# A change to a kernel

A Trainium2 kernel in Tile. Each change is traced through the code before it is run; then its result is given, and at the end why.

## The inputs

From the reference program:

~~~python
D_MODEL = 2048
BATCH = 1
SEQ = 256
DEPTH = 2
MEM_LEN = 256
EPS = 1e-6
ROPE_THETA = 10000.0
POOL_WINDOWS = (2, 4, 8, 16)
POOL_GROUPS = len(POOL_WINDOWS)
POOL_GC = D_MODEL // POOL_GROUPS
N_HEADS = 16
HEAD_DIM = D_MODEL // N_HEADS
IDX_HEADS = 16
IDX_DIM = 64
TOPK_MAX = 256
Q_BLOCK = 128
X_HEADS = 4
X_HEAD_DIM = 128
FFN_HIDDEN = ((8 * D_MODEL + 3 * 256 - 1) // (3 * 256)) * 256
ATTN_SPLITS = (N_HEADS * HEAD_DIM, HEAD_DIM, HEAD_DIM, IDX_HEADS * IDX_DIM, IDX_DIM, IDX_HEADS)
ATTN_IN = sum(ATTN_SPLITS)
N_POOL_LAYERS = (DEPTH + 1) // 2
N_ATTN_LAYERS = DEPTH // 2
HEAD_DIM_2 = 64
HALF_DIM = HEAD_DIM_2 // 2
N_MIXERS = 4
N_HEADS_PER_MIXER = 8
MIX_WIDTH = N_MIXERS * N_HEADS_PER_MIXER * HEAD_DIM_2
IN_COLS = 4 * MIX_WIDTH + N_HEADS_PER_MIXER
N_QK_NORMED = 3
RMS_EPS = 1e-6
DILATED_SEGMENTS = ((128, 1), (512, 4), (2048, 16))
MOBA_BLOCK = 256
MOBA_TOPK = 3
MOBA_Q_CHUNK = 64
NEG = -1e30
SCALE = HEAD_DIM_2 ** -0.5
_drawn_inputs = setup_inputs
def setup_inputs(seed=0):
    out = dict(first_inputs(seed))
    for name, value in second_inputs(seed + 1).items():
        if name != "x":
            out[name + "_2"] = value
    return out
def setup_inputs(seed=0):
    import zlib
    import numpy as np
    out = dict(_drawn_inputs(seed))
    spreads = {}
    factors = {'norm_xattn': 7.207,
     'norm_memory': 5.672,
     'norm_gain_2': 4.979,
     'q_norm_gain_2': 8.0,
     'k_norm_gain_2': 8.0}
    for name, (base, spread) in spreads.items():
        noise = np.random.default_rng([zlib.crc32(name.encode()), seed]).standard_normal(out[name].shape)
        drawn = base * np.exp(spread * noise) if base else spread * noise
        out[name] = jnp.asarray(drawn.astype(out[name].dtype))
    for name, factor in factors.items():
        out[name] = (out[name] * factor).astype(out[name].dtype)
    return out
~~~

## The kernel

This version passes the check below. Parts that the changes do not touch are left out, as marked.

~~~python
from contextlib import ExitStack
import numpy as np
import concourse.bacc as bacc
import concourse.bass as bass
import concourse.tile as tile
from concourse import mybir
from concourse.bass_utils import run_bass_kernel_spmd
F32 = mybir.dt.float32
F32R = mybir.dt.float32r
I32 = mybir.dt.int32
AF = mybir.ActivationFunctionType
OP = mybir.AluOpType
AX = mybir.AxisListType
S = 256
D = 2048
KC = 16
# ... lines 17 to 20 left out
RAW_BUFS, HL_BUFS = 4, 4
STAGES = ("pool", "x0", "f0", "dsa", "x1", "f1", "b0", "b1")
G_MIX, G_XA, G_FFN, G_MEM, G_FIN, G_2, G_PS = 0, 2, 4, 6, 7, 8, 10
C_ID, C_COLS, N_C1 = 0, 1, 2
C_CAUS, N_CD = 0, 3
# ... lines 26 to 28 left out
def _plan():
    p = []
    st = set(STAGES)
# ... lines 32 to 44 left out
    def ffn(i):
        h = 0
        for n in HB_PARTS:
            for j in range(h, h + n):
                p.append((("fg", i, j), 2048))
                p.append((("fu", i, j), 2048))
            for m in range(16):
                p.append((("fo", i, h, m), n * 128))
            h += n
    def dsa():
        p.append((("dki",), 1280))
        for j in range(8):
            p.append((("dqi", j), 2048))
        p.append((("dk",), 2048))
        p.append((("dv",), 2048))
        for j in range(16):
            p.append((("dq", j), 2048))
        for part in range(2):
            for j in range(8):
                p.append((("do", part, j), 2048))
    def blk(i):
        for j in range(16):
            p.append((("bg", i, j), 2048))
        p.append((("bf", i), 128))
        for m in (0, 2, 1, 3):
            for k in ("bq", "bk", "bv"):
                for j in range(4):
                    p.append(((k, i, m, j), 2048))
        for m in range(16):
            p.append((("bo", i, m), 12 * 128))
        for j in range(4):
            p.append((("bo2", i, j), 2048))
# ... lines 77 to 80 left out
    if "pool" in st:
        for g in range(4):
            p.append((("pw", g), 2048))
    if "x0" in st:
        xatt(0)
    if "f0" in st:
        ffn(0)
    if "dsa" in st:
        dsa()
    if "x1" in st:
        xatt(1)
    if "f1" in st:
        ffn(1)
    if "b0" in st:
        blk(0)
    if "b1" in st:
        blk(1)
    return p
class Net:
    def __init__(self, ctx, tc, A):
# ... lines 101 to 113 stand in the diff
            return A["w_" + k][key[1], key[2]]
        if k == "pw":
            return A["w_pw"][key[1]]
        if k == "fg":
            return A["w_fi"][key[1], key[2]]
        if k == "fu":
            return A["w_fi"][key[1], 44 + key[2]]
        if k == "fo":
            _, i, h, m = key
            n = dict(zip((0, 16, 32), HB_PARTS))[h]
            return A["w_fo"][i, m][:, h * 128:(h + n) * 128]
        if k in ("dki", "dk", "dv"):
            return A["w_" + k]
        if k in ("dqi", "dq"):
            return A["w_" + k][key[1]]
        if k == "do":
            return A["w_do"][key[1], key[2]]
        if k == "bg":
            return A["w_bg"][key[1], key[2]]
        if k == "bf":
            return A["w_bf"][key[1]]
        if k in ("bv", "bq", "bk"):
            return A["w_" + k][key[1], key[2], key[3]]
        if k == "bo":
            return A["w_bo"][key[1], key[2]]
        if k == "bo2":
            return A["w_bo2"][key[1], key[2]]
        raise KeyError(key)
    def _dma_to(self, n):
        while self.nd < min(n, len(self.plan)):
            key, o, f = self.plan[self.nd]
            t = self.wpool.tile([128, TF], F32, name="wraw", bufs=RAW_BUFS)
            self.nc.sync.dma_start(t[:, :f], self._wap(key)[:, o:o + f])
            self.raw[self.nd] = t
            self.nd += 1
# ... lines 149 to 170 stand in the diff
        return (*self.curt, o % tf)
    BUFS = {"t": 8, "fs2": 2, "P": 4, "PT": 3, "sq2": 4, "ny": 4, "rx": 4, "rot": 1, "QK": 3, "V2": 2}
    def tmp(self, tag="t", shape=(128, 256), dt=F32):
        pool = self.tpool if tag == "t" or shape[-1] <= 16 else self.ph
        return pool.tile(list(shape), dt, name=tag, tag=tag, bufs=self.BUFS.get(tag, 3))
# ... lines 176 to 185 stand in the diff
            except StopIteration:
                self.gens.remove(g)
        if self.feed is not None:
            self.feed()
    def drain(self):
        while self.gens:
            self.tick()
# ... lines 193 to 198 stand in the diff
            hi, lo, o = self.w(key, off + i * 128)
            nc.tensor.matmul(ps, hi[:, o:o + 128], x, start=(i == 0), stop=False, skip_group_check=True)
            nc.tensor.matmul(ps[:, 256:512], lo[:, o:o + 128], x[:, 0:256], start=False,
# ... lines 202 to 207 stand in the diff
        for i, x in enumerate(xs):
            hi, lo, o = self.w(key, off + i * 128)
            p = ps[:, 0:256]
            nc.tensor.matmul(p, hi[:, o:o + 128], x[:, 0:256], start=(first and i == 0), stop=False)
            nc.tensor.matmul(p, hi[:, o:o + 128], x[:, 256:512], start=False, stop=False)
# ... lines 213 to 218 stand in the diff
            nc.tensor.matmul(ps[0:n, :], hi[:, o:o + n], x, start=(i == 0), stop=False, skip_group_check=True)
            nc.tensor.matmul(ps[0:n, 256:512], lo[:, o:o + n], x[:, 0:256], start=False,
# ... lines 221 to 226 stand in the diff
            wh, wl = hi[:, o:o + n], lo[:, o:o + n]
            for b in range(2):
                xh, xl = x[:, b * 128:b * 128 + 128], x[:, 256 + b * 128:256 + b * 128 + 128]
# ... lines 230 to 235 stand in the diff
        else:
            self.evq.append(fn)
            try:
                next(self.stat)
            except StopIteration:
                self.stat = None
# ... lines 242 to 244 left out
    def summed(self, ps, n=128):
        nc = self.nc
        b = self.tmp()
        nc.scalar.activation(b[0:n], ps[0:n, 256:512], AF.Copy)
        t = self.tmp()
        nc.vector.tensor_add(t[0:n], ps[0:n, 0:256], b[0:n])
        return t[0:n]
    def scaled(self, ps, R, out, n=128):
        self.nc.gpsimd.tensor_tensor(out, self.summed(ps, n), R[0:n], op=OP.mult)
    def unit(self, key, xs, fn):
# ... lines 255 to 269 stand in the diff
        if fast:
            nc.scalar.activation(q, src, AF.Square)
        else:
            nc.gpsimd.tensor_tensor(q, src, src, op=OP.mult)
        if not first:
            nc.gpsimd.tensor_tensor(acc, acc, q, op=OP.add)
    def rsqrt(self, y, v, n):
        nc = self.nc
        h = self.tmp("rsh", (128, n))
        i = self.tmp("rsi", (128, n), I32)
        t = self.tmp("rst", (128, n))
        nc.vector.tensor_scalar(h, v, -0.5, None, op0=OP.mult)
        nc.vector.tensor_scalar(i, v.bitcast(I32), 1, None, op0=OP.arith_shift_right)
        nc.vector.tensor_scalar(y.bitcast(I32), i, -1.0, float(0x5F3759DF), op0=OP.mult, op1=OP.add)
        for _ in range(4):
            nc.vector.tensor_mul(t, y, y)
            nc.vector.tensor_mul(t, t, h)
            nc.vector.scalar_tensor_tensor(y, t, 1.5, y, op0=OP.add, op1=OP.mult)
# ... lines 288 to 293 left out
    def bcast(self, out, r):
# ... lines 295 to 299 left out
        nc.scalar.activation(out, p[:, 0:256], AF.Copy)
    def norm_gen(self, acc, Rn, Rb):
        p = self.rowsum(acc)
        v = self.tmp("rsv", (128, 2))
        self.nc.vector.tensor_scalar(v, p, 1.0 / D, EPS, op0=OP.mult, op1=OP.add)
        self.rsqrt(Rn, v, 2)
        yield
        self.bcast(Rb, Rn)
    def norm2_gen(self, acc, acc2, Rn, Rb, X1b):
# ... lines 309 to 313 left out
        nc.vector.tensor_scalar(v, p, 1.0 / D, EPS, op0=OP.mult, op1=OP.add)
        self.rsqrt(r1, v, 2)
        p = self.rowsum(acc2)
# ... lines 317 to 319 left out
        nc.vector.tensor_scalar(v, v, 1.0, EPS, op0=OP.mult, op1=OP.add)
        self.rsqrt(r2, v, 2)
        nc.vector.tensor_mul(Rn, r1, r2)
        yield
        self.bcast(Rb, Rn)
        self.bcast(X1b, r1)
    def gain(self, n, c):
        return self.gains[:, n * 16 + c:n * 16 + c + 1]
    def prep(self, nxt, m, fast=False):
        if nxt is None:
            return
        x = self.XT[:, m, :]
        if nxt == "out":
            if m % 4 == 3:
# ... lines 334 to 352 stand in the diff
            self.stat = self.norm2_gen(self.acc, self.acc2, self.Rn, self.Rb, self.X1b)
        else:
            self.stat = self.norm_gen(self.acc, self.Rn, self.Rb)
    def resid(self, ps, m, nxt):
        nc = self.nc
# ... lines 358 to 360 left out
        self.prep(nxt, m)
    def resid_m(self, ps, m, nxt):
        x = self.XT[:, m, :]
        self.nc.vector.tensor_add(x, ps[:, 0:256], x)
        self.prep(nxt, m, True)
    QB = ((0, 128), (128, 384))
    def scores(self, fill, mask=None, maskr=None):
        nc = self.nc
        s = self.ps("s")
        P = self.tmp("P", (128, 384))
        fill(s)
        src = s
        if mask is not None:
            nc.vector.tensor_add(P, s[:, 0:384], mask)
            src = P
        nm = self.tmp("nm", (128, 2))
        sums = self.tmp("sums", (128, 2))
        for b, (lo, hi) in enumerate(self.QB):
            nc.vector.tensor_reduce(nm[:, b:b + 1], src[:, lo:hi], axis=AX.X, op=OP.max, negate=True)
            nc.scalar.activation(P[:, lo:hi], src[:, lo:hi], AF.Exp, bias=nm[:, b:b + 1], scale=1.0,
                                 accum_out=sums[:, b:b + 1])
        return P, sums
    def normed(self, ps):
        nc = self.nc
        P, sums = ps
        rec = self.tmp("rec", (128, 2))
        nc.vector.reciprocal(rec, sums)
        for b, (lo, hi) in enumerate(self.QB):
            nc.vector.tensor_scalar(P[:, lo:hi], P[:, lo:hi], rec[:, b:b + 1], None, op0=OP.mult)
        return P
    def turned(self, P):
        nc = self.nc
        pt = self.ps("t")
        for c in (0, 128, 256):
            nc.tensor.transpose(pt[:, c:c + 128], P[:, c:c + 128], self.ident())
        PT = self.tmp("PT", (128, 384))
        nc.scalar.activation(PT, pt[:, 0:384], AF.Copy)
        return PT
    def weighted(self, outs, Vs, PTs):
        nc = self.nc
        for o, V, PT in zip(outs, Vs, PTs):
            nc.tensor.matmul(o, V(0), PT[:, 0:256], start=True, stop=False, skip_group_check=True)
        for o, V, PT in zip(outs, Vs, PTs):
            nc.tensor.matmul(o[:, 128:256], V(1), PT[:, 256:384], start=False, stop=True, skip_group_check=True)
    def pair_gen(self, fills, Vs, outs, done, mask=None):
        a = self.scores(fills[0], mask)
        yield
        P0 = self.normed(a)
        a = self.scores(fills[1], mask)
        yield
        T0 = self.turned(P0)
        P1 = self.normed(a)
        yield
        T1 = self.turned(P1)
        yield
        o = outs()
        self.weighted(o, Vs, (T0, T1))
        done(o)
    def mem_prep(self, mload):
# ... lines 420 to 433 stand in the diff
        nc = self.nc
        KT = self.kvp[i].tile([128, 4, 256], F32, name=f"KT{i}")
        self.KT[i] = KT
        def ev(ps, j):
            nc.vector.scalar_tensor_tensor(KT[:, j, :], self.summed(ps), 128.0 ** -0.5, self.Mb, op0=OP.mult,
                                           op1=OP.mult)
        for j in range(4):
            self.unit(("xk", i, j), self.M, lambda ps, j=j: ev(ps, j))
    def kv_v(self, i, stat=None):
# ... lines 443 to 446 left out
        for j in range(4):
            self.mm_n(pp, ("xv", i, j), self.M[4 * j:4 * j + 4], 512, j == 0, j == 3)
            if stat is not None and j >= 2:
                next(stat, None)
            self.tick()
        for b in range(2):
            nc.vector.tensor_scalar(VN[:, b, :], pp[b], self.Mn[:, b:b + 1], None, op0=OP.mult)
    def pool_gen(self, pm):
# ... lines 455 to 462 stand in the diff
        yield
        for g in range(4):
            win = 2 << g
            for hf in range(2):
                c0 = 4 * g + 2 * hf
                h = cur = pm.tile([128, 2, 272], F32, name="pc", tag="pc", bufs=4)
                nc.vector.memset(cur[:, :, 0:16], 0.0)
                nc.gpsimd.tensor_tensor(cur[:, :, 16:272], self.XT[:, c0:c0 + 2, :],
                                        self.Rb[:, None, :].to_broadcast([128, 2, 256]), op=OP.mult)
# ... lines 472 to 476 left out
                while sh < win:
                    nx = pm.tile([128, 2, 272], F32, name="pc", tag="pc", bufs=4)
                    if 2 * sh < win:
                        nc.vector.memset(nx[:, :, 0:16], 0.0)
                    nc.vector.tensor_add(nx[:, :, 16:272], cur[:, :, 16:272], cur[:, :, 16 - sh:272 - sh])
                    cur = nx
                    sh *= 2
                d = pm.tile([128, 2, 256], F32, name="pd", tag="pd", bufs=1)
                nc.vector.tensor_mul(d, cur[:, :, 16:272], cnt[:, g:g + 1, :].to_broadcast([128, 2, 256]))
# ... lines 486 to 492 stand in the diff
            for c in range(4):
                m = 4 * g + c
                ps = self.mm_m(("pw", g), c * 512, self.X[4 * g:4 * g + 4])
                x = self.XT[:, m, :]
                self.nc.vector.scalar_tensor_tensor(x, ps[:, 0:256], self.gain(G_PS, m), x, op0=OP.mult,
                                                    op1=OP.add)
            for c in range(4):
                self.prep(nxt, 4 * g + c, True)
# ... lines 501 to 506 stand in the diff
                             start=True, stop=True)
        nm = self.tmp("nm", (128, 2))
        nc.vector.tensor_reduce(nm, s.rearrange("p (b k) -> p b k", b=2), axis=AX.X, op=OP.max, negate=True)
        P = self.tmp("P", (128, 512))
        sums = self.tmp("sums", (128, 2))
        for b in range(2):
            nc.scalar.activation(P[:, b * 256:b * 256 + 256], s[:, b * 256:b * 256 + 256], AF.Exp,
                                 bias=nm[:, b:b + 1], scale=1.0, accum_out=sums[:, b:b + 1])
        rec = self.tmp("rec", (128, 2))
        nc.vector.reciprocal(rec, sums)
        for b in range(2):
            nc.vector.tensor_scalar(P[:, b * 256:b * 256 + 256], P[:, b * 256:b * 256 + 256],
                                    rec[:, b:b + 1], None, op0=OP.mult)
        yield
        pt = self.ps("t")
        for b in range(2):
            for k in range(2):
                nc.tensor.transpose(pt[:, k * 256 + b * 128:k * 256 + b * 128 + 128],
                                    P[:, b * 256 + k * 128:b * 256 + k * 128 + 128], self.ident())
        PT = self.tmp("PT", (128, 512))
        nc.scalar.activation(PT, pt, AF.Copy)
        yield
        o = self.ps("o")[:, 0:256]
# ... lines 530 to 538 stand in the diff
            self.kv_k(i)
        self.O = [None] * 4
        self.softmax_tables()
# ... lines 542 to 555 stand in the diff
        h0 = 0
        for n in HB_PARTS:
            H = [None] * n
            for j in range(n):
                st = {}
                def ev_g(ps, st=st):
                    g = self.tmp()
                    nc.gpsimd.tensor_tensor(g, self.summed(ps), self.Rb, op=OP.mult)
                    sg = self.tmp()
                    nc.scalar.activation(sg, g, AF.Silu)
                    s2 = self.tmp("fs2")
                    nc.gpsimd.tensor_tensor(s2, sg, self.Rb, op=OP.mult)
                    st["s"] = s2
                def ev_u(ps, st=st, j=j, H=H):
                    h = self.tmp()
                    nc.vector.tensor_mul(h, self.summed(ps), st["s"])
                    H[j] = self.hb(j)
                    self.split(H[j], h)
# ... lines 574 to 587 stand in the diff
        parts, rest = [], two_pi
        for _ in range(3):
            q = 2.0 ** (7 - np.floor(np.log2(rest)))
            parts.append(float(np.floor(rest * q) / q))
            rest -= parts[-1]
        parts.append(float(np.float32(rest)))
        magic = 1.5 * 2 ** 23
        pi_below = float(np.nextafter(np.float32(np.pi), np.float32(0)))
        for name, col in (("a", 0), ("i", 1)):
            inv = self.cst[:, C_COLS * 128 + 2 * col:C_COLS * 128 + 2 * col + 1]
            sgn = self.cst[:, C_COLS * 128 + 2 * col + 1:C_COLS * 128 + 2 * col + 2]
            ang = self.tmp()
            nc.vector.tensor_scalar(ang, pf, inv, None, op0=OP.mult)
            k = self.tmp()
            nc.vector.tensor_scalar(k, ang, float(1.0 / two_pi), magic, op0=OP.mult, op1=OP.add)
# ... lines 603 to 610 stand in the diff
            nc.vector.tensor_scalar(sn, sn, sgn, None, op0=OP.mult)
            b = self.tmp()
            nc.vector.tensor_scalar(b, ang, -1.0, None, op0=OP.mult)
            nc.vector.tensor_tensor(b, b, ang, op=OP.min)
# ... lines 615 to 620 stand in the diff
            nc.sync.dma_start(rot[a:a + half], x[a + half:a + 2 * half])
            nc.sync.dma_start(rot[a + half:a + 2 * half], x[a:a + half])
        yield
        c = x.shape[1]
        cb, sb = (t[0:n, None, :].to_broadcast([n, c, 256]) for t in (cs, sn))
        nc.gpsimd.tensor_tensor(x, x, cb, op=OP.mult)
        nc.vector.tensor_tensor(rot, rot, sb, op=OP.mult)
        yield
        nc.vector.tensor_add(x, x, rot)
        if then:
            then()
    def dsa(self, nxt):
# ... lines 633 to 641 stand in the diff
        QI = dp.tile([128, 8, 256], F32, name="QI")
        WI = dp.tile([128, 2, 16], F32, name="WI")
        VT = dp.tile([128, 256], F32, name="VT")
        VA = dp.tile([128, 2, 128], F32, name="VA")
        MASK = dp.tile([128, 384], F32R, name="MASK")
        QA, O = [None] * 16, [None] * 16
        st = {"qi": 0}
        ready = []
        ps = self.mm_few(("dki",), 80)
        def ev_ki(ps):
            self.scaled(ps, self.Rb, KW[:, 0, :], 80)
# ... lines 653 to 655 left out
            def gen():
# ... lines 657 to 661 left out
                yield
                yield from self.rope_gen(KW[0:64, 0:1, :], KW[0:64, 1:2, :], 32, *self.ropes["i"], then, 64)
            self.gens.append(gen())
        self.after(lambda: ev_ki(ps))
        self.tick()
        def ev_qi(ps, j):
            self.scaled(ps, self.Rb, QI[:, j, :])
            if j % 4 == 3:
# ... lines 670 to 672 left out
                self.gens.append(self.rope_gen(QI[:, j - 3:j + 1, :], rot, 32, *self.ropes["i"], then))
        for j in range(8):
            self.unit(("dqi", j), self.X, lambda ps, j=j: ev_qi(ps, j))
            if j == 5:
                self.gens.append(self.index_gen(st, QI, KI, WI, MASK, cd))
        def ev_k(ps):
            self.scaled(ps, self.Rb, KA[:, 0, :])
            def then():
                nc.vector.tensor_scalar(KA[:, 0, :], KA[:, 0, :], 128.0 ** -0.5, None, op0=OP.mult)
            self.gens.append(self.rope_gen(KA[:, 0:1, :], KA[:, 1:2, :], 64, *self.ropes["a"], then))
        self.unit(("dk",), self.X, ev_k)
        def ev_v(ps):
            self.scaled(ps, self.Rb, VT)
# ... lines 686 to 692 left out
            self.gens.append(gen())
        self.unit(("dv",), self.X, ev_v)
        def heads_gen(h):
# ... lines 696 to 707 left out
            yield
            P = [self.normed(x) for x in a]
            yield
            T = [self.turned(x) for x in P]
            yield
# ... lines 713 to 715 left out
            for r in range(2):
                O[h + r] = self.hb(h + r)
                self.split(O[h + r], o[:, r * 256:r * 256 + 256])
        def feed():
            if st.get("mask") and ready and st["next"] + 1 in ready:
                self.gens.append(heads_gen(st["next"]))
# ... lines 722 to 724 left out
        def ev_q(ps, j):
            self.scaled(ps, self.Rb, QA[j][:, 0, :])
            self.gens.append(self.rope_gen(QA[j][:, 0:1, :], QA[j][:, 1:2, :], 64, *self.ropes["a"],
                                           lambda: ready.append(j)))
        for j in range(16):
            QA[j] = self.big.tile([128, 2, 256], F32, name=f"qa{j}", tag=f"hb{j}", bufs=1)
            self.unit(("dq", j), self.X, lambda ps, j=j: ev_q(ps, j))
            if j == 0:
                self.softmax_tables()
        while O[7] is None:
            self.tick()
        for part in range(2):
            if part:
# ... lines 738 to 743 stand in the diff
                    self.resid(ps, 2 * t + c, nxt if part else None)
                self.tick()
    def index_gen(self, st, QI, KI, WI, MASK, cd):
        nc = self.nc
        acc = self.ph.tile([128, 384], F32, name="iacc")
        nc.vector.tensor_copy(acc, cd)
        h = 0
        while h < 16:
            if st["qi"] * 8 <= h:
                yield
                continue
            rels = []
            for r in range(2):
# ... lines 757 to 761 left out
                rel = self.tmp("P", (128, 384))
                nc.scalar.activation(rel, s[:, 0:384], AF.Relu)
                rels.append(rel)
            yield
            for r in range(2):
                for b, (lo, hi) in enumerate(self.QB):
                    nc.vector.scalar_tensor_tensor(acc[:, lo:hi], rels[r][:, lo:hi], WI[:, b, h + r:h + r + 1],
                                                   acc[:, lo:hi], op0=OP.mult, op1=OP.add)
            h += 2
        for r in range(8):
            for b, (lo, hi) in enumerate(self.QB):
                m8 = self.tmp("m8", (128, 8))
                nc.vector.max(m8, acc[:, lo:hi])
                nc.vector.match_replace(acc[:, lo:hi], m8, acc[:, lo:hi], -3e38)
            if r % 3 == 2:
                yield
        nc.vector.tensor_scalar(acc, acc, -2e38, NEG, op0=OP.is_gt, op1=OP.mult)
        nc.vector.tensor_add(MASK, acc, cd)
        st["mask"] = True
    def hn_gen(self, x, gain, put):
# ... lines 782 to 784 left out
        yield
# ... lines 786 to 788 left out
        nc.scalar.activation(y, p, AF.Ln, scale=1.0 / 64, bias=self.eps)
        nc.scalar.activation(y, y, AF.Exp, scale=-0.5)
# ... lines 791 to 802 left out
        ps = self.mm_few(("bf", i), 8)
# ... lines 804 to 808 left out
        nc.scalar.activation(l, l, AF.Exp, scale=-1.0)
# ... lines 810 to 816 left out
    def block2(self, i, nxt):
        nc = self.nc
        bp = self.ph
        first = self.fin
# ... lines 821 to 872 left out
        for m in (0, 2, 1, 3):
# ... lines 874 to 879 left out
            def forget_rows(qk, T=T):
                t = T[qk] = bp.tile([128, 8, 256], F32, name=("QF", "KF")[qk], tag="QK", bufs=3)
                cum_b = self.cum[64:72, None, :].to_broadcast([8, 8, 256])
                lo, hi = ((64, 96), (96, 64))[qk]
# ... lines 884 to 889 left out
            def pairs_ready(m=m, T=T, V=V):
                for j in range(4):
                    pairs.append(lambda j=j: pair(m, j, T[0], T[1], V))
            def ev(ps, qk, j, m=m, T=T, left=left, roped=roped, V=V):
                if m == 1:
                    if qk == 0:
                        nc.vector.scalar_tensor_tensor(T[0][:, j, :], self.summed(ps), 0.125, self.Rb,
                                                       op0=OP.mult, op1=OP.mult)
                    else:
                        self.scaled(ps, self.Rb, T[1][:, j, :])
                    return
                x = rx[:, j, :] if m == 3 else T[qk][:, j, :]
                self.scaled(ps, self.Rb, x)
# ... lines 903 to 907 left out
                def put(gain, y):
                    if m == 3:
                        for r in range(2):
                            sl = slice(64 * r, 64 * r + 64)
                            nc.vector.scalar_tensor_tensor(T[qk][0:64, 2 * j + r, :], x[sl], gain[sl], y[sl],
                                                           op0=OP.mult, op1=OP.mult)
                    else:
                        nc.vector.scalar_tensor_tensor(x, x, gain, y, op0=OP.mult, op1=OP.mult)
                        left[qk] -= 1
                        if left[qk] == 0:
                            rot = self.tmp("rot", (128, 4, 256))
                            self.gens.append(self.rope_gen(T[qk], rot, 32, self.c2(C_COS, 2), self.c2(C_SIN, 2),
                                                           roped_one))
                self.gens.append(self.hn_gen(x, self.hg[:, g:g + 1], put))
            for qk in range(2):
                if m == 3:
                    forget_rows(qk)
                for j in range(4):
                    self.unit(("bq" if qk == 0 else "bk", i, m, j), self.X, lambda ps, qk=qk, j=j: ev(ps, qk, j))
            pp = [self.ps("mm"), self.ps("mm")]
            for j in range(4):
                self.mm_n(pp, ("bv", i, m, j), self.X[4 * j:4 * j + 4], 512, j == 0, j == 3)
                self.tick()
            nc.vector.tensor_scalar(V[:, 0, :], pp[0], self.Rn[:, 0:1], None, op0=OP.mult)
            nc.scalar.activation(V[:, 1, :], pp[1], AF.Copy, scale=self.Rn[:, 1:2])
            if m in (1, 3):
# ... lines 934 to 945 stand in the diff
        nc = self.nc
        zs, ls = [], []
        def score(r):
            q, k = qks[r]
            z = self.ps("st"[r])
# ... lines 951 to 956 left out
            a = self.tmp("P", (128, 384))
            nc.scalar.activation(a, z[:, 0:384], AF.Abs)
            nc.scalar.activation(a, a, AF.Exp, scale=-1.0)
            nc.scalar.activation(a, a, AF.Ln, bias=1.0)
            zs.append(z)
            ls.append(a)
        def logs(r):
            nc.vector.scalar_tensor_tensor(ls[r], zs[r][:, 0:384], 0.0, ls[r], op0=OP.max, op1=OP.add)
        def weights(r):
# ... lines 966 to 972 left out
            PT = self.tmp("PT", (128, 384))
            nc.scalar.activation(PT, z[:, 0:384], AF.Exp)
            return PT
        score(0)
        yield
        logs(0)
        score(1)
        yield
        T0 = weights(0)
        logs(1)
        yield
        T1 = weights(1)
        yield
# ... lines 986 to 988 left out
    def run(self):
        nc, tc, ctx, A = self.nc, self.tc, self.ctx, self.A
        st = STAGES
        ctx.enter_context(tc.manual_schedule())
        cp = ctx.enter_context(tc.tile_pool(name="const", bufs=1))
        self.stats = ctx.enter_context(tc.tile_pool(name="stats", bufs=1))
        self.tpool = ctx.enter_context(tc.tile_pool(name="tmp", bufs=2))
        self.psum = ctx.enter_context(tc.tile_pool(name="ps", bufs=1, space=bass.MemoryType.PSUM))
        self.wpool = ctx.enter_context(tc.tile_pool(name="w", bufs=1))
        self.big = big = ctx.enter_context(tc.tile_pool(name="big", bufs=1))
        self.XT = big.tile([128, KC, S], F32, name="XT")
        XOP = big.tile([128, KC, 512], F32R, name="XOP")
        self.X = [XOP[:, c, :] for c in range(KC)]
# ... lines 1002 to 1006 left out
        self.gfin2 = cp.tile([128, 16], F32, name="gfin2")
# ... lines 1008 to 1010 left out
        self.acc2 = cp.tile([128, 256], F32, name="acc2")
        nc.sync.dma_start(self.gains, A["gains"])
# ... lines 1013 to 1015 left out
        first = {"pool": "stat", "x0": G_XA, "f0": G_FFN, "dsa": G_MIX + 1, "x1": G_XA + 1, "f1": G_FFN + 1,
                 "b0": "fin", "b1": G_2 + 1}
        def begin():
            nc.sync.dma_start(self.cst, A["consts"])
            nc.sync.dma_start(self.hg, A["hgain"])
            nc.sync.dma_start(self.fbias, A["fbias"])
            nc.scalar.activation(self.identr, self.ident(), AF.Copy)
            nc.vector.tensor_scalar(self.hg[:, 0::2], self.hg[:, 0::2], 0.125, None, op0=OP.mult)
            nc.vector.tensor_mul(self.gfin2, self.gains[:, G_FIN * 16:G_FIN * 16 + 16],
# ... lines 1025 to 1032 stand in the diff
        def phase(name):
            return tc.tile_pool(name=name, bufs=1)
        with phase("b1") as self.b1:
            self.KT, self.VN = {}, {}
            with ExitStack() as c0:
                self.kvp = [c0.enter_context(phase("kv0")), self.b1]
                if "x0" in st or "x1" in st:
                    with phase("mload") as mload:
                        self.mem_prep(mload)
                begin()
                with phase("poolmix") as pm:
                    if "pool" in st:
                        self.gens.append(self.pool_gen(pm))
                    if "x0" in st:
                        self.kv_v(0, self.norm_gen(self.macc, self.Mn, self.Mb))
                        self.kv_k(0)
                        self.kv_k(1)
                    elif "x1" in st:
                        for _ in self.norm_gen(self.macc, self.Mn, self.Mb):
                            pass
                    self.drain()
                    if "pool" in st:
                        self.pool_mix(nxt("pool"))
# ... lines 1056 to 1067 stand in the diff
            if "f1" in st:
                with phase("ff1") as self.ph:
                    self.ffn(1, nxt("f1"))
        if "b0" in st or "b1" in st:
            with phase("b2") as self.ph:
                self.cst2 = self.ph.tile([128, N_C2 * 128], F32, name="cst2")
                nc.sync.dma_start(self.cst2, A["consts2"])
                self.stickr = self.ph.tile([128, 128], F32R, name="stickr")
                self.diagr = self.ph.tile([128, 128], F32R, name="diagr")
                m = self.tmp()
                nc.sync.dma_start(m, A["masks"])
                nc.scalar.activation(self.stickr, m[:, 0:128], AF.Copy)
                nc.scalar.activation(self.diagr, m[:, 128:256], AF.Copy)
                self.fin = "b0" in st
                if "b0" in st:
                    self.block2(0, nxt("b0"))
                if "b1" in st:
                    self.block2(1, nxt("b1"))
def _consts():
# ... lines 1087 to 1099 left out
    mult = ((dist >= 0) & (dist <= 128)) * 1 + ((dist >= 0) & (dist % 4 == 0)) + ((dist >= 0) & (dist % 16 == 0))
# ... lines 1101 to 1103 left out
    return {
        "consts": blocks(N_C1, a=(C_ID, np.eye(128)), b=(C_COLS, cols)),
        "constd": blocks(N_CD, a=(C_CAUS, caus), b=(C_CAUS + 2, caus)),
        "consts2": blocks(
# ... lines 1108 to 1110 left out
            g=(C_COS, np.cos(ang)), h=(C_SIN, np.sin(ang) * sgn[:, None])),
# ... lines 1112 to 1115 left out
def _cols(w, lo=0, hi=None):
# ... lines 1117 to 1170 left out
def _build(arrays):
    nc = bacc.Bacc("TRN2", target_bir_lowering=False, num_devices=1)
    A = {n: nc.dram_tensor(f"in_{n}_dram", v.shape, mybir.dt.from_np(v.dtype), kind="ExternalInput").ap()
         for n, v in arrays.items()}
    A["out"] = nc.dram_tensor("out_0_dram", (128, KC, S), F32, kind="ExternalOutput").ap()
# ... lines 1176 to 1186 left out
~~~

## The check

Each version is built for the chip and then run in the instruction-level simulator with its race detector on. The run must end, and the outputs must be finite and agree with the reference within bounds. A version can fail by a data race, a semaphore race, a deadlock, NaN or inf, wrong values, a read of memory that it has not written, or a refusal by the build. The simulator fills memory that was never written with NaN and refuses most reads of bytes that still belong to an earlier tile. Tile gives a tile its slot at its first write; tiles of one tag take their slots in the order in which the code first writes them, while other ready work may be reordered; a deadlock over slots is found when the kernel is built.

## Change 1, to the kernel above

~~~diff
--- before.py
+++ after.py
@@ -101,13 +101,14 @@
         self.tc, self.nc, self.A = tc, tc.nc, A
         self.ctx = ctx
         self.plan = [(key, o, min(_tf(key), f - o)) for key, f in _plan() for o in range(0, f, _tf(key))]
-        self.nd = self.ns = self.nx = 0
+        self.nd = self.ns = self.nl = self.nx = 0
         self.raw, self.hl = {}, {}
         self.cur = None
         self.gens = []
         self.evq = []
         self.stat = None
         self.feed = None
+        self.late, self.soon = [], []
     def _wap(self, key):
         k, A = key[0], self.A
         if k in ("xk", "xv", "xq", "xo"):
@@ -149,22 +150,29 @@
     def _split_to(self, n):
         while self.ns < min(n, len(self.plan)):
             self._dma_to(self.ns + 1)
-            key, o, f = self.plan[self.ns]
+            f = self.plan[self.ns][2]
             t = self.raw.pop(self.ns)
             hi = self.wpool.tile([128, TF], F32R, name="whi", bufs=HL_BUFS)
+            self.nc.scalar.activation(hi[:, :f], t[:, :f], AF.Copy)
+            self.hl[self.ns] = (hi, t, f)
+            self.ns += 1
+    def _lo_to(self, n):
+        while self.nl < min(n, len(self.plan)):
+            self._split_to(self.nl + 1)
+            hi, t, f = self.hl[self.nl]
             lo = self.wpool.tile([128, TF], F32R, name="wlo", bufs=HL_BUFS)
-            self.nc.scalar.activation(hi[:, :f], t[:, :f], AF.Copy)
             self.nc.vector.tensor_sub(lo[:, :f], t[:, :f], hi[:, :f].bitcast(F32))
-            self.hl[self.ns] = (hi, lo)
-            self.ns += 1
+            self.hl[self.nl] = (hi, lo)
+            self.nl += 1
     def w(self, key, o):
         tf = _tf(key)
         want = (key, o // tf * tf)
         if self.cur != want:
             i = self.nx
             assert self.plan[i][:2] == want, (self.plan[i], want)
+            self._lo_to(i + HL_BUFS - 1)
             self._split_to(i + HL_BUFS)
-            self._dma_to(i + HL_BUFS + RAW_BUFS)
+            self._dma_to(i + HL_BUFS - 1 + RAW_BUFS)
             self.nx += 1
             self.cur = want
             self.curt = self.hl.pop(i)
@@ -176,10 +184,13 @@
     def hb(self, c, dt=F32R):
         return self.big.tile([128, 512], dt, name=f"hb{c}", tag=f"hb{c}", bufs=1)
     def ps(self, name):
+        if name == "o":
+            self.flush_soon()
         return self.psum.tile([128, 512], F32, name=name, tag=name, bufs={"mm": 3, "s": 2, "t": 2, "o": 1}[name])
     def ident(self, a=0, b=128):
         return self.cst[a:b, a:b]
     def tick(self):
+        self.flush_soon()
         for g in list(self.gens):
             try:
                 next(g)
@@ -193,6 +204,7 @@
     def softmax_tables(self):
         self.nc.scalar.preload_act_table_set("natural_log_exp_and_others")
     def mm_t(self, key, off, xs):
+        self.flush(1)
         nc, ps = self.nc, self.ps("mm")
         n = len(xs)
         for i, x in enumerate(xs):
@@ -202,6 +214,7 @@
                              stop=(i == n - 1), skip_group_check=True)
         return ps
     def mm_m(self, key, off, xs, ps=None, first=True, last=True):
+        self.flush(1)
         nc = self.nc
         ps = ps or self.ps("mm")
         n = len(xs)
@@ -213,6 +226,7 @@
             nc.tensor.matmul(p, lo[:, o:o + 128], x[:, 0:256], start=False, stop=(last and i == n - 1))
         return ps
     def mm_few(self, key, n):
+        self.flush(1)
         nc, ps = self.nc, self.ps("mm")
         for i, x in enumerate(self.X):
             hi, lo, o = self.w(key, i * n)
@@ -221,6 +235,7 @@
                              stop=(i == KC - 1), skip_group_check=True)
         return ps
     def mm_n(self, pp, key, xs, n, first=True, last=True):
+        self.flush(1)
         nc = self.nc
         for i, x in enumerate(xs):
             hi, lo, o = self.w(key, i * n)
@@ -230,6 +245,13 @@
                 nc.tensor.matmul(pp[b], xh, wh, start=(first and i == 0), stop=False)
                 nc.tensor.matmul(pp[b], xh, wl, start=False, stop=False)
                 nc.tensor.matmul(pp[b], xl, wh, start=False, stop=(last and i == len(xs) - 1))
+    def flush_soon(self):
+        while self.soon:
+            self.soon.pop(0)()
+    def flush(self, keep=0):
+        self.flush_soon()
+        while len(self.late) > keep:
+            self.late.pop(0)()
     def after(self, fn):
         if self.stat is None:
             fn()
@@ -255,15 +277,17 @@
         ps = self.mm_t(key, 0, xs)
         self.after(lambda: fn(ps))
         self.tick()
-    def split(self, out, src, scale=None):
-        nc = self.nc
+    def split(self, out, src, scale=None, late=False):
+        nc = self.nc
+        hi, lo = out[:, 0:256], out[:, 256:512]
         if scale is None:
-            nc.scalar.activation(out[:, 0:256], src, AF.Copy)
-            nc.vector.tensor_sub(out[:, 256:512], src, out[:, 0:256].bitcast(F32))
+            nc.scalar.activation(hi, src, AF.Copy)
+            fn = lambda: nc.vector.tensor_sub(lo, src, hi.bitcast(F32))
         else:
-            nc.scalar.activation(out[:, 0:256], src, AF.Copy, scale=scale)
-            nc.vector.scalar_tensor_tensor(out[:, 256:512], src, scale, out[:, 0:256].bitcast(F32),
-                                           op0=OP.mult, op1=OP.subtract)
+            nc.scalar.activation(hi, src, AF.Copy, scale=scale)
+            fn = lambda: nc.vector.scalar_tensor_tensor(lo, src, scale, hi.bitcast(F32), op0=OP.mult,
+                                                        op1=OP.subtract)
+        (self.late if late else self.soon).append(fn)
     def sq_acc(self, acc, src, first, fast=False):
         nc = self.nc
         q = acc if first else self.tmp()
@@ -334,19 +358,21 @@
                 self.nc.sync.dma_start(self.A["out"][:, m - 3:m + 1, :], self.XT[:, m - 3:m + 1, :])
             return
         if nxt == "fin":
-            g = self.tmp()
-            self.nc.gpsimd.tensor_scalar(g, x, self.gain(G_FIN, m), None, op0=OP.mult)
-            self.split(self.X[m], x, self.gfin2[:, m:m + 1])
+            self.split(self.X[m], x, self.gfin2[:, m:m + 1], True)
             self.sq_acc(self.acc, x, m == 0)
-            self.sq_acc(self.acc2, g, m == 0)
+            q = self.tmp() if m else self.acc2
+            self.nc.scalar.activation(q, x, AF.Square, scale=self.gain(G_FIN, m))
+            if m:
+                self.nc.gpsimd.tensor_tensor(self.acc2, self.acc2, q, op=OP.add)
             return
         if nxt != "stat":
-            self.split(self.X[m], x, self.gain(nxt, m))
+            self.split(self.X[m], x, self.gain(nxt, m), True)
         self.sq_acc(self.acc, x, m == 0, fast and m % 2 == 1 or nxt == "stat")
     def new_norm(self):
         self.Rn = self.stats.tile([128, 2], F32, name="Rn", tag="Rn", bufs=2)
         self.Rb = self.stats.tile([128, 256], F32, name="Rb", tag="Rb", bufs=2)
     def start_norm(self, kind=None):
+        self.flush()
         self.new_norm()
         if kind == "fin":
             self.X1b = self.stats.tile([128, 256], F32, name="X1b", tag="X1b", bufs=1)
@@ -420,14 +446,21 @@
         nc = self.nc
         self.M = [self.hb(m) for m in range(16)]
         self.macc = self.b1.tile([128, 256], F32, name="macc")
+        ts = []
         for q in range(4):
             t = mload.tile([128, 4, 256], F32, name="mraw", tag="mraw", bufs=4)
             nc.sync.dma_start(t, self.A["memT"][:, q * 4:q * 4 + 4, :])
+            ts.append(t)
             self._dma_to(q + 1)
+        for q in range(4):
             for c in range(4):
                 m = q * 4 + c
-                self.split(self.M[m], t[:, c, :], self.gain(G_MEM, m))
-                self.sq_acc(self.macc, t[:, c, :], m == 0)
+                self.split(self.M[m], ts[q][:, c, :], self.gain(G_MEM, m), True)
+                self.sq_acc(self.macc, ts[q][:, c, :], m == 0)
+                self.flush(1)
+            self._split_to(q + 1)
+            self._lo_to(q + 1)
+        self.flush()
         self.Mn = self.b1.tile([128, 2], F32, name="Mn")
         self.Mb = self.b1.tile([128, 256], F32, name="Mb")
     def kv_k(self, i):
@@ -455,8 +488,12 @@
         nc = self.nc
         cnt = pm.tile([128, 4, 256], F32, name="cnt")
         nc.sync.dma_start(cnt, self.A["cnt"])
-        for _ in range(4):
-            yield
+        yield
+        for m in range(KC):
+            self.prep("stat", m)
+            if m % 8 == 7:
+                yield
+        yield
         self.new_norm()
         for _ in self.norm_gen(self.acc, self.Rn, self.Rb):
             yield
@@ -486,7 +523,9 @@
                 nc.vector.tensor_sub(d, d, hk[:, :, 16:272])
                 for c in range(2):
                     self.split(self.X[c0 + c], d[:, c, :], self.gain(G_MIX, c0 + c))
-                yield
+                self.flush()
+                if g > 1 or hf:
+                    yield
     def pool_mix(self, nxt):
         for g in range(4):
             pss = []
@@ -501,6 +540,8 @@
     def xatt_gen(self, i, h, Q):
         nc = self.nc
         KT, VN = self.KT[i], self.VN[i]
+        if h < 3 or i == 0:
+            yield
         s = self.ps("s")
         for b in range(2):
             nc.tensor.matmul(s[:, b * 256:b * 256 + 256], Q[:, b * 128:b * 128 + 128], KT[:, h, :],
@@ -530,9 +571,11 @@
         for k in range(2):
             nc.tensor.matmul(o, VN[:, k, h * 128:h * 128 + 128], PT[:, k * 256:k * 256 + 256],
                              start=(k == 0), stop=(k == 1))
-        self.O[h] = self.hb(h) if i else self.oxp.tile([128, 512], F32R, name=f"ox{h}")
-        self.split(self.O[h], o)
+        O = self.O
+        O[h] = self.hb(h) if i else self.oxp.tile([128, 512], F32R, name=f"ox{h}")
+        self.split(O[h], o)
     def xattn(self, i, nxt):
+        nc = self.nc
         self.start_norm()
         if i not in self.KT:
             self.kv_v(i)
@@ -542,14 +585,25 @@
         for h in range(4):
             Q = self.tmp("rx")
             def ev(ps, Q=Q, h=h):
-                self.scaled(ps, self.Rb, Q)
+                nc.vector.tensor_mul(Q, self.summed(ps), self.Rb)
                 self.gens.append(self.xatt_gen(i, h, Q))
             self.unit(("xq", i, h), self.X, ev)
         if i == 0:
             self.kv_v(1)
-        self.drain()
+            self.drain()
+        pss = {}
+        while self.gens:
+            if self.O[2] is not None and not pss:
+                self.flush()
+                pss = {m: self.mm_m(("xo", i, 0), m * 512, self.O[0:3], last=False) for m in range(2)}
+            self.tick()
+        self.flush()
         for m in range(16):
-            self.resid_m(self.mm_m(("xo", i, m // 4), m % 4 * 512, self.O), m, nxt)
+            if m in pss:
+                ps = self.mm_m(("xo", i, 0), m * 512 + 384, self.O[3:4], pss[m], first=False)
+            else:
+                ps = self.mm_m(("xo", i, m // 4), m % 4 * 512, self.O)
+            self.resid_m(ps, m, nxt)
     def ffn(self, i, nxt):
         nc = self.nc
         self.start_norm()
@@ -574,14 +628,18 @@
                 self.unit(("fg", i, h0 + j), self.X, ev_g)
                 self.unit(("fu", i, h0 + j), self.X, ev_u)
             last = h0 + n == 44
+            self.flush()
             for m in range(16):
                 self.unit(("fo", i, h0, m), H, lambda ps, m=m: self.resid(ps, m, nxt if last else None))
             h0 += n
-    def rope_tables(self):
-        nc = self.nc
-        pi = self.tmp("P", (128, 256), I32)
+    def rope_gen0(self):
+        nc = self.nc
+        self.cd = self.rt.tile([128, N_CD * 128], F32, name="cd")
+        nc.sync.dma_start(self.cd, self.A["constd"])
+        pi = self.rt.tile([128, 256], I32, name="pi")
         nc.sync.dma_start(pi, self.A["positions"].to_broadcast([128, 256]))
-        pf = self.tmp("PT")
+        pf = self.rt.tile([128, 256], F32, name="pf")
+        yield
         nc.vector.tensor_copy(pf, pi)
         self.ropes = {}
         two_pi = 2.0 * np.pi
@@ -603,8 +661,8 @@
             nc.vector.tensor_scalar(k, k, -magic, None, op0=OP.add)
             for part in parts:
                 nc.vector.scalar_tensor_tensor(ang, k, -part, ang, op0=OP.mult, op1=OP.add)
-            sn = self.ph.tile([128, 256], F32, name="sin" + name)
-            cs = self.ph.tile([128, 256], F32, name="cos" + name)
+            sn = self.rt.tile([128, 256], F32, name="sin" + name)
+            cs = self.rt.tile([128, 256], F32, name="cos" + name)
             a = self.tmp()
             nc.vector.tensor_scalar(a, ang, pi_below, -pi_below, op0=OP.min, op1=OP.max)
             nc.scalar.activation(sn, a, AF.Sin)
@@ -615,6 +673,7 @@
             nc.vector.tensor_scalar(b, b, float(np.pi / 2), None, op0=OP.add)
             nc.scalar.activation(cs, b, AF.Sin)
             self.ropes[name] = (cs, sn)
+            yield
     def rope_gen(self, x, rot, half, cs, sn, then=None, n=128):
         nc = self.nc
         for a in range(0, n, 2 * half):
@@ -633,9 +692,7 @@
         nc = self.nc
         self.start_norm()
         dp = self.ph
-        cd = dp.tile([128, N_CD * 128], F32, name="cd")
-        nc.sync.dma_start(cd, self.A["constd"])
-        self.rope_tables()
+        cd = self.cd
         KW = dp.tile([80, 2, 256], F32, name="KW")
         KI = dp.tile([128, 256], F32, name="KI")
         KA = dp.tile([128, 2, 256], F32, name="KA")
@@ -738,6 +795,7 @@
                 while O[15] is None:
                     self.tick()
                 self.feed = None
+            self.flush()
             for t in range(8):
                 for c in range(2):
                     ps = self.mm_t(("do", part, t), c * 1024, O[8 * part:8 * part + 8])
@@ -934,12 +992,14 @@
                 pairs_ready()
         while any(y is None for y in Y[0:12]):
             self.tick()
+        self.flush()
         for m in range(16):
             self.resid(self.mm_t(("bo", i, m), 0, Y[0:12]), m, None)
             self.tick()
         while pairs or self.gens:
             self.tick()
         self.feed = None
+        self.flush()
         for m in range(16):
             self.resid_m(self.mm_m(("bo2", i, m // 4), m % 4 * 512, Y[12:16]), m, nxt)
     def stick_gen(self, qks, Vs, outs, done):
@@ -1025,8 +1085,10 @@
                                  self.gains[:, G_2 * 16:G_2 * 16 + 16])
             for q in range(4):
                 nc.sync.dma_start(self.XT[:, 4 * q:4 * q + 4, :], A["xT"][:, 4 * q:4 * q + 4, :])
-            for m in range(KC):
-                self.prep(first[st[0]], m)
+            if st[0] != "pool":
+                for m in range(KC):
+                    self.prep(first[st[0]], m)
+                self.flush()
         def nxt(s):
             k = st.index(s) + 1
             return first[st[k]] if k < len(st) else "out"
@@ -1056,12 +1118,16 @@
                 if "x0" in st:
                     with phase("ox") as self.oxp, phase("xa0") as self.ph:
                         self.xattn(0, nxt("x0"))
-            if "f0" in st:
-                with phase("ff0") as self.ph:
-                    self.ffn(0, nxt("f0"))
-            if "dsa" in st:
-                with phase("dsa") as self.ph:
-                    self.dsa(nxt("dsa"))
+            with phase("rt") as self.rt:
+                if "dsa" in st:
+                    self.gens.append(self.rope_gen0())
+                if "f0" in st:
+                    with phase("ff0") as self.ph:
+                        self.ffn(0, nxt("f0"))
+                self.drain()
+                if "dsa" in st:
+                    with phase("dsa") as self.ph:
+                        self.dsa(nxt("dsa"))
             if "x1" in st:
                 with phase("xa1") as self.ph:
                     self.xattn(1, nxt("x1"))
~~~

### Trace

1. The diff, in order.
 - `__init__`: counter `nl`, lists `late` and `soon`.
 - `_split_to`/`_lo_to`/`w`: the weight split becomes two stages over `wraw`, `whi`, `wlo`, with new lookaheads.
 - `ps`, `tick`, all four `mm_*`: calls of `flush_soon` or `flush(1)`.
 - `split`: the hi half at once, the lo subtraction queued.
 - `prep("fin")`: ScalarE Square with a gain scale into `acc2`.
 - `start_norm`, `mem_prep`, `pool_gen`: flushes; the "stat" squares move into `pool_gen`; one yield fewer.
 - `xatt_gen`/`xattn`: an extra yield, `Q` made on VectorE, two early partial `xo` sums in PSUM tag `mm`.
 - `ffn`, `dsa`, `block2`: flushes. `rope_tables` becomes `rope_gen0` on pool `rt`.
 - `begin`/`run`: preps conditional; phase `rt` around ff0 and dsa.

2. Weight pipeline. `w` at piece i runs `_lo_to(i + 3)`, `_split_to(i + 4)`, `_dma_to(i + 7)`. Raw tiles whose lo is not done are i+3 to i+6, which is four, equal to `RAW_BUFS`. Raw i+6 takes the slot of raw i+2, whose last reader is lo i+2, emitted one call earlier.
 - At i=0 after `mem_prep`: nl=ns=nd=4, then nd=7, so raw 4, 5, 6 replace 0, 1, 2, all read.
 - At i=1: lo 3 exists already, hi 4 replaces hi 0, whose matmuls precede, since `cur` has moved on; nd=8.
 - At i=2: `_lo_to(5)` makes lo 4 in the slot of lo 0.
 - At i=100: lo 102 replaces lo 98, hi 103 replaces hi 99, raw 106 replaces raw 102.
 - At the end `min(n, len(self.plan))` stops all three.

 `self.hl.pop(i)` needs a pair, and nl > i always holds except if the tail clipped it; at the last i, nl equals the plan length. `_lo_to` rewrites the triple as `(hi, lo)`. No order cycle: every slot's old readers are emitted before its new writer.

3. Does a matmul ever read a lo half still in a list? Except for the pool stage, whose X `pool_gen` writes, stage inputs in X come from `prep`, which calls `split(..., True)`. `mm_*` starts with `flush(1)`, leaving one entry. The matmuls running while preps queue read H, O or Y. The exception is `pool_mix`: it reads `X[4g:4g+4]` while the pending entry belongs to X[4g-1], another chunk. Next-stage reads come after `start_norm`, which opens with `self.flush()`. Closed there for the stages whose `start_norm` is printed; block2's own call is in left-out lines.

4. H in ffn: `self.split(H[j], h)` goes to `soon`. The source `h` is a `t` tile of 8 slots. While `stat` lives, events queue: `fg` 0 queued, `fu` 0 queued, then both run when the norm ends. If a third had queued, ev_g would create b, t, g, sg: four more tiles after `h`, under eight. `tick` flushes directly after. `self.flush()` precedes the `fo` units. Closed.

5. PSUM tag `o` has one slot, and the deferred subtraction reads `o`. Could the next `o` tile be written first? `ps("o")` calls `flush_soon` before handing out the tile, so the last read is emitted before the first write. In heads_gen both splits of one `o` are queued and flushed by the next `tick` or `ps("o")`. Closed.

6. Source changed before its late subtraction? Prep reads `XT[:, m, :]`. The next write to that chunk is in the following stage, after `start_norm`. In `mem_prep` the sources `ts[q]` have `bufs=4` for four tiles, and `self.flush()` ends it before `mload` closes. In `pool_gen`, `d` has one slot and `self.flush()` follows each pair. Closed.

7. `pool_gen`: yields are 1, then after m=7 and m=15, then one more: four, as before. `prep("stat", m)` takes `acc` as q at m=0 through `first`, so `acc` is written before it is accumulated. XT's DMAs and `identr` are issued in `begin()`, before the first tick. At g=0,hf=0 and g=1,hf=0 the yield is dropped; at g=0,hf=1 it remains. Only the interleaving alters.

8. Fin: `activation(q, x, AF.Square, scale=gain)` computes (x·g)², the same as squaring the old `g`. The scale is a [128,1] SBUF operand, which the Trainium skill's ScalarE page allows. At m=0 `q` is `acc2` itself; later GpSimd adds `q`, all in SBUF. Legal.

9. `xatt_gen`, i=1: heads 0 to 2 yield once extra, head 3 does not. Does `O[2] is not None` imply O[0] and O[1]? Their generators were appended no later, have equal yields and run in list order, so yes. `self.flush()` emits their lo halves. If that branch runs, `mm_m(("xo", 1, 0), 0 and 512, O[0:3], last=False)` reads offsets 0, 128, 256 and 512, 640, 768; the later calls read 384 and 896. All lie below 1024. `_tf` is left out; in that branch an assertion would fire for a piece of 512 columns, because 384 would then come after 512. The choice of exactly two m fits a piece of 1024 or more, but the printed lines do not prove it. `flush(1)` inside does not touch weights, and the attention generators call no `w`.

10. Accumulation, if that branch runs: m=0 takes one `mm` bank, m=1 another, of three. The first matmul has start true, the third x ends with stop false. The resumed call has `first=False`, so start is false, and its last matmul stops. The Trainium skill's PSUM page says `first_mm` clears bits only in its own bank and quadrants; the transposes and score matmuls between go to tags `s`, `t`, `o`, other banks. Bits survive, the sum continues. m=2 takes the third slot, and m=3 waits for the read of pss[0], emitted earlier. If heads 2 and 3 end in one tick, `gens` is empty, `pss` stays empty and the ordinary branch runs. For i=0 `self.drain()` does the same. `self.flush()` precedes the reads of O[3].

11. Q: `tensor_mul(Q, self.summed(ps), self.Rb)`, all SBUF, four `rx` slots for four heads, so the delayed reader keeps its slot.

12. `rope_gen0`: runs in ticks of ffn(0). `cd`, `pi`, `pf`, and the four tables are single tiles in `rt`. The DMAs come in its first step, the read of `pi` in its second, tracked per tile. Its `ang`, `k`, `a`, `b` of tag `t` live within one step after `flush_soon`, inside eight slots so far as printed. Nothing of ffn holds a `t` tile across a tick: the gate value is `fs2`. `self.drain()` completes the generator before `dsa` reads `self.ropes` and `self.cd`. Sin and Silu alternate on ScalarE; the ScalarE page says the back end puts a load before every activation that needs one.

13. Space: `rt` holds 1536 + 1024 + 1024 + 4·1024 = 7680 bytes. In dsa, 5632 of these were in the phase before, so growth is 2048. ffn gains 7680, but its phase holds little beside `fs2`. TF and some tiles are left out, so no total can be formed.

14. Block2 and dsa outputs: `self.flush()` stands before `bo`, before `bo2` and before each `do` part. Splits inside left-out lines of block2 cannot be traced, but every tick and every `mm_*` flushes `soon`.

15. No fault is shown. The riskiest new access is the deferred read of PSUM tile `o`, closed by `if name == "o": self.flush_soon()`. The remaining doubts are the unseen `_tf` and the 2048 bytes in dsa. The forecast is that the version passes.

Verdict before the run: it passes the check (chance of passing: 85 in 100).

### Result

The version passed the check.

## Why change 1 passed

A near version deadlocked:

~~~text
DeadlockException: Deadlock detected!
Tile o_1723 (needed by I-1724, InstMatmult from kernel.py::565) is waiting for a slot of tag 'o' (without tag= or offset=, a tile's tag is its name) of pool 'ps' (bufs=1); all of that tag's slots are held by o_1718.
Tile wraw_1753 (needed by I-1754, InstDMACopy from kernel.py::147) is waiting for a slot of tag 'wraw' (without tag= or offset=, a tile's tag is its name) of pool 'w' (bufs=4); all of that tag's slots are held by wraw_1607, wraw_1629, wraw_1686, wraw_1704.
If the tiles on a line above must be live at the same time, raise bufs= for their tag or give some of them another tag.
  line 1242, in kernel: nc = _build(arrays)
[cut]
~~~

From that version to this one (the hunks that bear on the fault; 3 others are left out):

~~~diff
--- before.py
+++ after.py
@@ -109,5 +109,5 @@
         self.stat = None
         self.feed = None
-        self.late = []
+        self.late, self.soon = [], []
     def _wap(self, key):
         k, A = key[0], self.A
@@ -185,8 +185,11 @@
         return self.big.tile([128, 512], dt, name=f"hb{c}", tag=f"hb{c}", bufs=1)
     def ps(self, name):
+        if name == "o":
+            self.flush_soon()
         return self.psum.tile([128, 512], F32, name=name, tag=name, bufs={"mm": 3, "s": 2, "t": 2, "o": 1}[name])
     def ident(self, a=0, b=128):
         return self.cst[a:b, a:b]
     def tick(self):
+        self.flush_soon()
         for g in list(self.gens):
             try:
@@ -243,5 +246,9 @@
                 nc.tensor.matmul(pp[b], xh, wl, start=False, stop=False)
                 nc.tensor.matmul(pp[b], xl, wh, start=False, stop=(last and i == len(xs) - 1))
+    def flush_soon(self):
+        while self.soon:
+            self.soon.pop(0)()
     def flush(self, keep=0):
+        self.flush_soon()
         while len(self.late) > keep:
             self.late.pop(0)()
@@ -271,5 +278,5 @@
         self.after(lambda: fn(ps))
         self.tick()
-    def split(self, out, src, scale=None):
+    def split(self, out, src, scale=None, late=False):
         nc = self.nc
         hi, lo = out[:, 0:256], out[:, 256:512]
@@ -281,5 +288,5 @@
             fn = lambda: nc.vector.scalar_tensor_tensor(lo, src, scale, hi.bitcast(F32), op0=OP.mult,
                                                         op1=OP.subtract)
-        self.late.append(fn)
+        (self.late if late else self.soon).append(fn)
     def sq_acc(self, acc, src, first, fast=False):
         nc = self.nc
~~~

The change could most easily have broken where a queued lo subtraction still reads a PSUM tile of tag `o`, which has one slot. In `xatt_gen`, `self.split(O[h], o)` emits only the ScalarE copy; the VectorE read of `o` waits in a list. The slot is free only after that read. If the next head's `o` matmul is emitted first, it waits for a slot whose last reader comes behind it.

The near version did this. `self.late.append(fn)` put every subtraction in one list, `tick` emptied nothing, and `flush(1)` at each `mm_*` keeps the newest entry. The message names o_1723, needed by an `InstMatmult`, waiting while o_1718 holds the slot. The pair is likely two heads of `xatt_gen`. The stalled `wraw_1753` is likely a consequence.

The passing version sends such splits to `soon`, and `ps` runs `self.flush_soon()` when `name == "o"`, before the tile is handed out; `tick` flushes as well. Only splits whose sources are `XT` chunks or `ts[q]`, both in SBUF, stay in `late`. The deciding rule, one slot freed by its last reader while `tc.manual_schedule()` keeps every engine in the written order, comes from the code's `"o": 1`, its `tc.manual_schedule()` and the message.

On a chip. No chip run of this version is shown, and a pass in the simulator leaves that open.

The trace in hindsight. The forecast was right. Step 5 decided it: `ps("o")` calls `flush_soon` first, which is exactly what the near version lacked.

At least two statements are false. Step 1 says of `pool_gen` "one yield fewer"; the opening still has four, but the loop drops from eight to six, so two fewer. Step 2 says lo i+2 was "emitted one call earlier"; the previous call reaches only `_lo_to(i + 2)`, index i+1. Lo i+2 is emitted in the same call, by `_lo_to(i + 3)`, before `_dma_to(i + 7)`, so the slot is still safe.

Steps 9 and 13 rested on the left-out `_tf` and sizes, steps 3 and 14 on left-out lines of block2. The pass settles for this build that the `xo` pieces meet the assertion in order, that the space suffices, and that the unseen splits do no harm in the simulator.

To carry over. When a read of a single-slot PSUM tile is moved into a deferred list, check that the list is emptied before the next tile of that tag is written, and that a flush which keeps one entry cannot be keeping that read.
